# A change to a kernel

A Trainium2 kernel in Tile. Each change is traced through the code before it is run; then its result is given, and at the end why.

## The inputs

From the reference program:

~~~python
D_MODEL = 1024
BATCH = 1
SEQ = 256
DEPTH = 1
D_POOL = D_MODEL // 2
POOL_WINDOWS = (2, 4, 8, 16)
N_POOL_GROUPS = len(POOL_WINDOWS)
POOL_GROUP_DIM = D_POOL // N_POOL_GROUPS
V_HEAD_DIM = 64
N_HEADS = (D_MODEL // 2) // V_HEAD_DIM
D_ATTN = N_HEADS * V_HEAD_DIM
D_MIX = D_POOL + D_ATTN
QK_NOPE_DIM = 64
QK_ROPE_DIM = 32
QK_DIM = QK_NOPE_DIM + QK_ROPE_DIM
Q_LORA_RANK = D_MODEL // 4
KV_LORA_RANK = D_MODEL // 8
ROPE_THETA = 10000.0
Q_BLOCK = 128
D_IN_PROJ = D_POOL + Q_LORA_RANK + KV_LORA_RANK + QK_ROPE_DIM
N_EXPERTS = 32
TOP_K = 4
D_EXPERT = D_MODEL
SWIGLU_ALPHA = 1.702
SWIGLU_LIMIT = 7.0
MOE_BLOCK = 128
RMS_EPS = 1e-6
HEAD_DIM = 64
N_HEADS_2 = D_MODEL // HEAD_DIM
ML_HEADS = N_HEADS_2 // 4
FOX_HEADS = (N_HEADS_2 - ML_HEADS) // 2
MOBA_HEADS = N_HEADS_2 - ML_HEADS - FOX_HEADS
FOX_W = FOX_HEADS * HEAD_DIM
ML_W = ML_HEADS * HEAD_DIM
MOBA_W = MOBA_HEADS * HEAD_DIM
ML_CHUNK = 64
ML_CONV = 4
MOBA_BLOCK = 256
MOBA_TOPK = 3
ALIBI_MAX = 8.0
def setup_inputs(seed=0):
    out = dict(first_inputs(seed))
    for name, value in second_inputs(seed + 1).items():
        if name != "x":
            out[name + "_2"] = value
    return out
def setup_inputs(seed=0):
    import zlib
    import numpy as np
    out = dict(_drawn_inputs(seed))
    spreads = {}
    factors = {'b_gate_up': 8.0,
     'b_down': 8.0,
     'b_ada_2': 5.238,
     'norm1_g_2': 8.0,
     'norm2_g_2': 8.0,
     'fox_f_bias_2': 8.0,
     'fox_q_g_2': 8.0,
     'fox_k_g_2': 8.0,
     'ml_conv_b_2': 64.0,
     'ml_i_bias_2': 64.0,
     'ml_f_bias_2': 8.0,
     'ml_h_g_2': 53.041,
     'moba_q_g_2': 8.0,
     'moba_k_g_2': 8.0}
    for name, (base, spread) in spreads.items():
        noise = np.random.default_rng([zlib.crc32(name.encode()), seed]).standard_normal(out[name].shape)
        drawn = base * np.exp(spread * noise) if base else spread * noise
        out[name] = __import__('jax').numpy.asarray(drawn.astype(out[name].dtype))
    for name, factor in factors.items():
        out[name] = (out[name] * factor).astype(out[name].dtype)
    return out
~~~

## The kernel

This version passes the check below. Parts that the changes do not touch are left out, as marked.

~~~python
import math
from contextlib import contextmanager
import numpy as np
import concourse.bass as bass
import concourse.tile as tile
from concourse import mybir
from concourse._compat import with_exitstack
F32 = mybir.dt.float32
F32R = mybir.dt.float32r
BF = mybir.dt.bfloat16
I32 = mybir.dt.int32
U32 = mybir.dt.uint32
AF = mybir.ActivationFunctionType
OP = mybir.AluOpType
AX = mybir.AxisListType
PSUM = bass.MemoryType.PSUM
P = 128
T = 256
NT = 2
D = 1024
KD = 8
E = 32
CAP = 64
GRP = 4
OVF = 20
NH = 8
FOX, ML, MOBA = 6, 4, 6
FF = 2816
EPS = 1e-6
NEG = -1.0e30
# ... lines 31 to 41 stand in the diff
        ("g_final", 8), ("pool_scale", 4), ("b_pool", 4))
ROWS = ("b_router", "fox_f_bias_2", "ml_i_bias_2", "ml_f_bias_2")
COLS = {}
NVEC = 0
# ... lines 46 to 51 stand in the diff
    for name, n in VECS:
        v = arrays.pop(name).reshape(-1)
        if v.size == 64:
            v = np.concatenate([v, v])
        cols.append(v.reshape(n, P).T)
    rows = np.concatenate([arrays.pop(name).reshape(1, -1) for name in ROWS], axis=1)
    cols.append(np.repeat(rows, P, axis=0))
    cols.append(np.ascontiguousarray(arrays.pop("positions").reshape(NT, P).T).view(np.float32))
    arrays["vecs"] = np.ascontiguousarray(np.concatenate(cols, axis=1))
    arrays["w_router"] = np.ascontiguousarray(arrays["w_router"].reshape(KD, P, E).transpose(1, 0, 2))
    bias = arrays["b_gate_up"].reshape(E, 2, 2, 512).transpose(2, 0, 1, 3)
    arrays["bias"] = np.ascontiguousarray(np.repeat(bias[:, None], 2, axis=1).reshape(P, 2, 512))
    def block(name, k, nk, o, n):
# ... lines 65 to 76 stand in the diff
    return arrays
def specs():
    out = []
    def add(key, *src):
        out.append((key, src))
# ... lines 82 to 93 left out
    for g in HEAD:
        if g == "pool":
            add("w_pool", "w_pool", 0, 4, 0, P)
        elif g == "ada":
            ada(1)
        elif g < 2:
            add(("w_op", g), "w_out", 0, 4, g * 512, 512)
# ... lines 101 to 114 stand in the diff
            dn(e)
    off = {"fq": (0, 384), "fk": (384, 384), "fv": (768, 390), "mqk": (1158, 512), "mv": (1670, 256),
           "mo": (1926, 264), "bq": (2190, 384), "bk": (2574, 384), "bv": (2958, 384)}
    for g in PROJ:
        if isinstance(g, int):
# ... lines 120 to 134 left out
ADA = [(0, 2048, k, 1) for k in range(8)] + [(2048, 2048, k, 1) for k in range(8)] + [
    (4096, 1024, k, 2) for k in range(0, 8, 2)] + [(5120, 1024, k, 2) for k in range(0, 8, 2)]
# ... lines 137 to 143 stand in the diff
ASTEP = 2
QSTEP = (0, 1)
ADAT = (10, 11, 13, 15, 15, 15, 16, 17, 18, 20, 20, 20, 20)
F1 = 2
HT = 3
# ... lines 149 to 171 stand in the diff
        n = len(bb.instructions)
        yield
        last = {}
        info = mybir.DependencyInfo(mybir.DependencyClass.NoSync, mybir.DependencyReason.DATA)
        for i in bb.instructions[n:]:
            if i.engine in engines:
                if i.engine in last:
                    self.tc.add_manual_dep(i, last[i.engine], info, reason="ordered")
                last[i.engine] = i.name
    def nm(self, s):
        self.uid += 1
        return f"{s}_{self.uid}"
    def tl(self, pool, shape, tag, bufs=1, dt=F32):
        return pool.tile(shape, dt, name=self.nm(tag), tag=tag, bufs=bufs)
    def acc(self):
        return self.ps.tile([P, 512], F32, name=self.nm("acc"), tag="acc", bufs=4)
    def tr(self):
        return self.ps.tile([P, 512], F32, name=self.nm("tr"), tag="tr", bufs=4)
# ... lines 190 to 211 stand in the diff
                self.slots.remove(g)
            self.held_by[key] = got
            v = self.granule(got[0], len(got))[:shape[0], :n]
            if len(shape) == 3:
                v = v.rearrange("p (a b) -> p a b", a=shape[1])
# ... lines 217 to 225 stand in the diff
        if tag == "c":
            return self.ringp.tile([P, RING_W], dt, name=self.nm("cols"), tag=f"cols{i % 2}", bufs=1)
        return self.granule((SPL if tag == "s" else BIG)[i % (3 if tag == "s" else 2)])
    def big(self, shape, dt, tag="b"):
        n = 1
        for d in shape[1:]:
            n *= d
# ... lines 233 to 245 stand in the diff
        self.slots += self.held_by.pop(key)
        self.pump()
# ... lines 248 to 254 left out
    def mm(self, out, l, r, start, stop):
        self.nc.tensor.matmul(out, lhsT=l, rhs=r, start=start, stop=stop, skip_group_check=True)
# ... lines 257 to 262 left out
    def split(self, w, pool=None, gain=None, pin=False):
        nc = self.nc
        hi, lo = self.halves(w, self.pair() if pool is None else None, pool)
        if gain is None:
            i = nc.scalar.copy(hi, w)
            j = nc.vector.tensor_tensor(lo, w, hi, op=OP.subtract)
            if pin:
                self.tc.keep_in_program_order(i)
                self.tc.keep_in_program_order(j)
# ... lines 272 to 276 left out
    def halves(self, w, t, pool=None):
# ... lines 278 to 280 left out
        if pool is None:
            hi, lo = t[:, :n], t[:, RING_W // 2:RING_W // 2 + n]
# ... lines 283 to 317 left out
    def meansq(self, dst, src, n, scratch):
        self.nc.scalar.activation(scratch, src, AF.Square, bias=0.0, scale=1.0 / math.sqrt(n), accum_out=dst)
    def warm(self, n):
        p = self.tr()
        for i in range(n):
            self.nc.tensor.transpose(p[:, :P], self.ident, self.ident)
    def rows_T(self, src, nk, k0, tt, hi, lo):
        nc = self.nc
        for g in range(0, nk, 4):
            p = self.tr()
            for j in range(4):
                nc.tensor.transpose(p[:, j * P:(j + 1) * P], src[:, (g + j) * P:(g + j + 1) * P], self.ident)
            t = p.rearrange("p (a b) -> p a b", a=4)
            dh, dl = (d[:, k0 + g:k0 + g + 4, tt * P:(tt + 1) * P] for d in (hi, lo))
            nc.scalar.copy(dh, t)
            nc.vector.tensor_tensor(dl, t, dh, op=OP.subtract)
    def plan_loads(self):
        a, at = self.a, 0
        for key, src in specs():
            if src[0] == "moe":
                _, e, i, k, n = src
# ... lines 339 to 346 stand in the diff
                at += P * nk * n
                if nk == 1 and key == "w_kv_b" or (key[0] == "ada" and nk == 1):
                    w, shape = w.rearrange("(p b) -> p b", p=P), [P, n]
                    if key[0] == "ada":
# ... lines 351 to 353 left out
                self.plan(key, w, shape)
    def constants(self):
# ... lines 356 to 359 left out
        self.x = c.tile([P, NT, D], F32, name="x")
        xs = a["x"].rearrange("b (t p) d -> p (b t) d", p=P)
        for tt in range(NT):
            self.tc.keep_in_program_order(nc.sync.dma_start(self.x[:, tt, :], xs[:, tt, :]))
# ... lines 364 to 368 left out
        self.ident = c.tile([P, P], F32, name="ident")
        nc.gpsimd.memset(self.ident, 1.0)
        nc.gpsimd.affine_select(self.ident, self.ident, pattern=[[1, P]], compare_op=OP.is_equal, fill=0.0, base=0,
# ... lines 372 to 396 left out
    def constants3(self):
# ... lines 398 to 401 left out
        for q in range(4):
            r = slice(32 * q, 32 * q + 32)
            nc.gpsimd.tensor_copy(self.selb[r, q // 2, :], self.ident[r, r])
    def rope_tables(self, hp):
# ... lines 406 to 410 left out
        for i in range(16):
            g.tensor_scalar(ang[:, :, i], pf, float(np.float32(10000.0) ** np.float32(-i / 16.0)), None, op0=OP.mult)
# ... lines 413 to 441 left out
    def rope(self, hp, dst, src, tt, heads):
# ... lines 443 to 446 left out
        x1, x2 = src[:, :, 0:16], src[:, :, 16:32]
# ... lines 448 to 454 left out
    def attention(self, pool, n, scores, bias_of, val, scale, finish, bank, point, columns=False):
        nc = self.nc
        for h in range(0, n, 2):
# ... lines 458 to 479 left out
            for i in range(2):
                p = self.tr()
                for j in range(3):
                    nc.tensor.transpose(p[:, j * P:(j + 1) * P], s[:, i, j * P:(j + 1) * P], self.ident)
# ... lines 484 to 500 left out
            point(h, 2)
            finish(h, p[:, :T].rearrange("p (t h d) -> p t h d", t=2, h=2), r[:, :, :, None].to_broadcast([P, 2, 2, 64]))
# ... lines 503 to 509 stand in the diff
            scr = tl(hp, [P, D], "scr", 1, BF)
            self.route_tiles(hp)
# ... lines 512 to 516 left out
            wr = lambda k: self.split(self.chunk(("w_r", min(k, 4)))[:, k % 4 * (k > 3):][:, :2], hp, ga(k))
            ws = []
            with self.ordered(ET.Activation, ET.DVE, ET.PE):
# ... lines 520 to 523 left out
                for tt in range(NT):
                    self.meansq(ms[:, tt:tt + 1], self.x[:, tt, :], D, scr)
# ... lines 526 to 537 left out
            for k in range(0, KD, 2):
# ... lines 539 to 542 left out
                if k != 4:
                    self.release(("w_r", min(k, 4)))
# ... lines 545 to 555 left out
            for tt in range(NT):
# ... lines 557 to 561 left out
                for j in range(3):
                    nc.tensor.transpose(p[:, j * P:(j + 1) * P], lat[:, j * P:(j + 1) * P], self.ident)
# ... lines 564 to 570 left out
            wq = self.chunk("w_q_b")
            qT = self.big([96, NH, T], F32, "c")
            kT = self.big([96, NH, T], F32, "c")
            for tt in range(NT):
# ... lines 575 to 583 left out
                for h in range(0, NH, 4):
                    p = self.tr()
                    for j in range(4):
                        nc.tensor.transpose(p[:96, j * P:(j + 1) * P], q[:, h + j, :], self.ident)
                    nc.scalar.copy(qT[:, h:h + 4, tt * P:(tt + 1) * P], p[:96].rearrange("p (a b) -> p a b", a=4))
            self.release("w_q_b")
            wkv = self.chunk("w_kv_b").rearrange("p (h d) -> p h d", h=NH)
# ... lines 591 to 593 left out
            for tt in range(NT):
                nc.tensor.transpose(p[:96, tt * P:(tt + 1) * P], krz[:, tt, :], self.ident)
# ... lines 596 to 607 left out
            self.release("w_kv_b")
# ... lines 609 to 619 left out
            def flush():
                while late:
                    i, ya = late.pop()
                    q = self.tr()
                    for tt in range(NT):
                        nc.tensor.transpose(q[:, tt * P:(tt + 1) * P], ya[:, tt, :], self.ident)
# ... lines 626 to 629 left out
            def wsplit(k, n):
                if k < 4:
                    return self.split(self.chunk(("w_op", n))[:, k:k + 2, :], hp, self.vcol("g_out_pool", k, 2))
                w = self.chunk(("w_out", k))[:, :, n * 512:(n + 1) * 512]
# ... lines 634 to 645 left out
            def fill():
# ... lines 647 to 649 left out
                for n in range(2):
# ... lines 651 to 655 left out
                    self.release(("w_op", n))
# ... lines 657 to 661 left out
            def between(h, c):
# ... lines 663 to 669 left out
                if i == 3:
# ... lines 671 to 675 left out
                    self.release(("w_out", 4))
# ... lines 677 to 689 left out
            self.release(("w_out", 6))
            self.route(hp)
    def pool_setup(self, hp):
        nc, tl, a = self.nc, self.tl, self.a
# ... lines 694 to 700 left out
        for g, w in enumerate((2, 4, 8, 16)):
# ... lines 702 to 707 left out
            g_.tensor_tensor(mg[:, g, 144:272], mg[:, g, 0:P], self.ident, op=OP.subtract)
# ... lines 709 to 711 left out
            g_.tensor_tensor(mg[:, g, 0:P], mg[:, g, 0:P], self.ident, op=OP.subtract)
    def pool_in(self, hp, H, rx, gain):
        nc, tl = self.nc, self.tl
        pu = [self.acc(), self.acc()]
        for k in range(0, KD, 2):
            w = self.split(self.chunk(("w_u", k - k % 4))[:, k % 4:k % 4 + 2, :], hp, gain(k))
# ... lines 718 to 723 left out
        for tt in range(NT):
            nc.scalar.activation(u[:, tt, :], pu[tt], AF.Copy, scale=rx[:, tt:tt + 1])
        return u
    def pool_out(self, hp, u, Mh, Ml, ms):
        nc, tl, mg = self.nc, self.tl, self.mg
        w = self.chunk("w_pool")
# ... lines 730 to 749 left out
        self.release("w_pool")
        p = self.tr()
        for tt in range(NT):
# ... lines 753 to 767 left out
    def ada_step(self, n):
        nc = self.nc
        for i in range(self.adan, self.adan + n):
            o, m, k, nk = ADA[i]
            first, last = i in GRPS, i + 1 in GRPS
            w = self.chunk(("ada", i)).rearrange("p a (b c) -> p (a b) c", c=512)
            if MODE[i] == "d":
                for j in range(4):
# ... lines 776 to 780 left out
                    self.tc.keep_in_program_order(ins)
                if not first:
                    self.release(self.aacc[0])
                self.aacc = ("ada", i), w
                if not last:
# ... lines 786 to 789 left out
            if self.aacc and (last or MODE[i] == "p"):
# ... lines 791 to 795 left out
            for x, (key, w, cs) in enumerate(pieces):
                for j in range(4):
                    ins = nc.tensor.matmul(self.adap[32 * j:32 * j + 32, :], lhsT=cs[j].to_broadcast([P, 32]), rhs=w[:, j],
                                           start=self.adas, stop=last and x == len(pieces) - 1, skip_group_check=True,
                                           tile_position=(0, 32 * j))
                    if j == 0:
                        self.tc.keep_in_program_order(ins)
                self.adas = False
                self.release(key)
            if last:
# ... lines 806 to 809 left out
    def ada_finish(self, o, m):
# ... lines 811 to 813 left out
        for i in range(4):
            nc.tensor.transpose(p[:, i * P:(i + 1) * P], self.mr[:, i * P:(i + 1) * P], self.ident)
# ... lines 816 to 831 left out
    def rowbc(self, dst, colsl, scale=1.0):
        nc = self.nc
        for n in range(2):
            p = self.tr()
            for j in range(4):
                k = n * 4 + j
                self.mm(p[:, j * P:(j + 1) * P], colsl[:, k:k + 1].to_broadcast([P, P]), self.ident, True, True)
            nc.scalar.activation(dst[:, n * 512:(n + 1) * 512], p, AF.Copy, scale=scale)
    def route_tiles(self, hp):
        tl = self.tl
# ... lines 842 to 847 left out
    def route_setup(self, hp):
        c, tl = self.const, self.tl
        self.hh = self.big([P, NT, D], F32R, "c")
        self.hl = self.big([P, NT, D], F32R, "c")
        self.hT.append(tl(hp, [P, 1024], "wh", 3).rearrange("p (a b) -> p a b", a=4))
        self.lp = self.tr()
        self.G, self.rk, self.sel = (c.tile([P, NT, E], F32, name=n) for n in ("G", "rk", "sel"))
        self.rf = c.tile([P, NT], F32, name="rf")
    def route_part(self, tt, n, scr):
# ... lines 857 to 860 left out
        for j in range(4):
            nc.tensor.transpose(p[:, j * P:(j + 1) * P], x[:, j * P:(j + 1) * P], self.ident)
        self.meansq(self.hs[:, tt, n:n + 1], x, D, scr[:, sl])
# ... lines 864 to 869 left out
    def route_split(self, tt, n):
# ... lines 871 to 874 left out
        lo = nc.vector.tensor_tensor(self.hl[:, tt, sl], x, self.hh[:, tt, sl], op=OP.subtract)
        if n:
            self.tc.keep_in_program_order(hi)
            self.tc.keep_in_program_order(lo)
    def route(self, hp):
        nc, tl = self.nc, self.tl
        sel = self.sel
        lg, v8, i8, if8 = self.rt
        for tt in range(NT):
# ... lines 884 to 904 left out
    def gate_values(self, mp):
        nc, sel = self.nc, self.sel
        lg, v8 = self.rt[:2]
        ex = self.tl(mp, [P, NT, E], "ex")
        nv = self.tl(mp, [P, NT], "nv")
        gs = self.tl(mp, [P, NT], "gs")
        keep = self.tc.keep_in_program_order
        keep(nc.vector.tensor_scalar(nv, v8[:, :, 0], -1.0, None, op0=OP.mult))
        for tt in range(NT):
            keep(nc.scalar.activation(ex[:, tt, :], lg[:, tt, :], AF.Exp, bias=nv[:, tt:tt + 1], scale=1.0))
        for tt in range(NT):
# ... lines 916 to 918 left out
        for tt in range(NT):
            nc.vector.tensor_scalar(self.G[:, tt, :], ex[:, tt, :], gs[:, tt:tt + 1], None, op0=OP.mult)
    def counts(self, mp):
        nc = self.nc
        p = self.tr()
        for tt in range(NT):
            self.mm(p[:, 0:E], self.ones, self.sel[:, tt, :], tt == 0, tt == 1)
        cm = self.tl(mp, [P, 1], "cm")
        nc.vector.tensor_reduce(out=cm, in_=p[:, 0:E], axis=AX.X, op=OP.max)
        self.cmax = mp.tile([P, 1], I32, name="cmax")
        nc.vector.tensor_copy(self.cmax, cm)
        self.cnt = mp.tile([P, E], I32, name="cnt")
        nc.vector.tensor_copy(self.cnt, p[:, 0:E])
        self.Go = mp.tile([P, NT, E], F32, name="Go")
# ... lines 933 to 938 stand in the diff
            xg, ST, pend = {}, {}, {}
            PM = {}
            acts, turned = {}, {}
            def select(g):
                e0 = g * GRP
                Pm = tl(mp, [P, NT, GRP, CAP], "Pm", 1, F32R)
                for tt in range(NT):
                    nc.vector.tensor_tensor(Pm[:, tt], self.rk[:, tt, e0:e0 + GRP][:, :, None].to_broadcast([P, GRP, CAP]),
                                            self.iota_c[:, None, :].to_broadcast([P, GRP, CAP]), op=OP.is_equal)
                PM[g] = Pm
            def scale(g):
                rg = tl(mp, [P, GRP * CAP], "rg")
# ... lines 951 to 956 left out
            def part(g, p, k, i):
                src = (self.hh, self.hl)[i]
                for j in range(2):
                    for tt in range(NT):
                        self.mm(p[:, j * 256:(j + 1) * 256], src[:, tt, (k + j) * P:(k + j + 1) * P],
                                PM[g][:, tt].rearrange("p a b -> p (a b)"), i + j + tt == 0, i == 1 and tt == 1)
            def evac(g, p, k, rg):
                x = tl(mp, [P, 2, GRP * CAP], "xg", 4)
# ... lines 965 to 973 left out
            def gather_first():
# ... lines 975 to 983 left out
                self.gate_values(mp)
            def scat_T(g):
                s_ = tl(mp, [P, GRP, T], "ST", 1, F32R)
                for e in range(0, GRP, 2):
                    p = self.tr()
                    for j in range(2):
                        for tt in range(NT):
                            for s in range(2):
                                self.mm(p[64 * s:64 * s + 64, j * T + tt * P:j * T + (tt + 1) * P],
                                        PM[g][:, tt, e + j].bitcast(F32), self.ident, True, True)
                    nc.vector.tensor_copy(s_[:, e:e + 2, :], p.rearrange("p (a b) -> p a b", a=2))
                ST[g] = s_
            def gate_up(e, rg, hooks):
                g, i = divmod(e, GRP)
                pg, pu = self.acc(), self.acc()
                sb = tl(mp, [P, 2, CAP], "sb", 2, F32R)
                nc.gpsimd.tensor_copy(sb, self.selb[:, :, e:e + 1].to_broadcast([P, 2, CAP]))
# ... lines 1001 to 1014 stand in the diff
                        hooks[k]()
                acts[e] = self.swiglu(mp, pg, pu)
            def turn(e):
                act = acts.pop(e)
                p = self.tr()
                for j in range(4):
                    nc.tensor.transpose(p[:, j * P:(j + 1) * P], act[:, j * P:(j + 1) * P], self.ident)
                aT = turned[e] = tl(mp, [P, 4, P], "aT", 1)
                nc.scalar.activation(aT.rearrange("p a b -> p (a b)"), p, AF.Copy, scale=0.5)
                if e == E - 1:
                    self.tc.keep_in_program_order(self.table(6))
# ... lines 1026 to 1039 stand in the diff
                j = nc.vector.tensor_tensor(yl, pd, yh, op=OP.subtract)
                if e == E - 1:
# ... lines 1042 to 1048 stand in the diff
                    for w, hi, lo in self.pre:
                        keep(nc.scalar.copy(hi, w))
                pend[e] = yh, yl
            def scatter(e):
                g, i = divmod(e, GRP)
                ys = pend.pop(e)
                for tt in range(NT):
                    for s in range(2):
                        p = self.tr()
                        for j in range(2):
                            ins = nc.tensor.matmul(p, lhsT=ST[g][64 * s:64 * s + 64, i, tt * P:(tt + 1) * P],
                                                   rhs=ys[j][64 * s:64 * s + 64, :], start=j == 0, stop=j == 1)
                            self.tc.keep_in_program_order(ins)
                        d = self.x[:, tt, s * 512:(s + 1) * 512]
# ... lines 1063 to 1083 stand in the diff
                hooks = {}
                if e - 2 in pend:
# ... lines 1086 to 1092 left out
                if e == 0:
                    self.counts(mp)
                    self.late_constants()
# ... lines 1096 to 1101 stand in the diff
                    rg = scale(e // GRP + 1)
                if e in (OVF, E - 1):
                    turn(e)
                    scatter(e - 1)
                    if e // GRP not in ST:
                        scat_T(e // GRP)
# ... lines 1108 to 1115 stand in the diff
            self.y = self.granule(YAT).rearrange("p (a b) -> p a b", a=NT)
            self.s = self.const.tile([P, NT, 4], F32, name="sz")
            scr = tl(mp, [P, D], "sg", 1, BF)
            def sums(tt, h):
# ... lines 1120 to 1122 left out
                if tt and h:
                    nc.vector.tensor_tensor_reduce(out=scr[:, sl], in0=x[:, tt, sl], in1=x[:, tt, sl], scale=1.0 / D,
                                                   scalar=0.0, op0=OP.mult, op1=OP.add, accum_out=s[:, h:h + 1])
                else:
                    self.meansq(s[:, h:h + 1], x[:, tt, sl], D, scr[:, sl])
                self.meansq(s[:, 2 + h:3 + h], y[:, tt, sl], D, scr[:, sl])
# ... lines 1129 to 1132 left out
    def swiglu(self, mp, pg, pu):
        nc = self.nc
        gc = mp.tile([P, 512], F32, name=self.nm("gc"), tag="gc", bufs=1)
        sg = mp.tile([P, 512], F32, name=self.nm("sg"), tag="sg", bufs=1)
        uc = mp.tile([P, 512], F32, name=self.nm("uc"), tag="uc", bufs=1)
# ... lines 1138 to 1143 left out
    def overflow(self, mp, room):
        nc, tc, a = self.nc, self.tc, self.a
        wm = a["moe"]
        bg = a["b_gate_up"].rearrange("l e n -> (l e) n")
        def piece(src):
            w = mp.tile([P, 512], F32, name=self.nm("ow"), tag="Pm", bufs=1)
            nc.gpsimd.dma_start(w, src)
            return w
        def expert(e, tt, hT):
            pd = [self.acc(), self.acc()]
            for n in range(2):
                ps = [self.acc(), self.acc()]
# ... lines 1156 to 1163 stand in the diff
                    c = i * 1024 + n * 512
                    b = room[:, 1024 + 512 * i:1536 + 512 * i]
                    nc.gpsimd.dma_start(b, bg[e:e + 1, c:c + 512].to_broadcast([P, 512]))
                    nc.vector.tensor_tensor(b, ps[i], b, op=OP.add)
                    gu.append(b)
                act = self.swiglu(mp, gu[0], gu[1])
                p = self.tr()
                for j in range(4):
                    nc.tensor.transpose(p[:, j * P:(j + 1) * P], act[:, j * P:(j + 1) * P], self.ident)
                aT = mp.tile([P, 4, P], F32, name=self.nm("oT"), tag="aT", bufs=1)
# ... lines 1174 to 1181 stand in the diff
                nc.vector.scalar_tensor_tensor(d, pd[i], self.Go[:, tt, e:e + 1], d, op0=OP.mult, op1=OP.add)
        eng = [mybir.EngineType.PE, mybir.EngineType.Activation, mybir.EngineType.DVE, mybir.EngineType.Pool]
        m = nc.values_load(self.cmax[0:1, 0:1], engines=eng, min_val=0, max_val=T)
        with tc.If(m > CAP):
            for tt in range(NT):
                hT = room[:, :1024].rearrange("p (a b) -> p a b", a=KD)
                for g in range(0, KD, 4):
# ... lines 1189 to 1193 left out
                    for j in range(4):
                        nc.tensor.transpose(p[:, j * P:(j + 1) * P], h[:, j * P:(j + 1) * P], self.ident)
# ... lines 1196 to 1211 left out
    def row_scale(self, bp, r):
        nc = self.nc
        p = self.tr()
        for tt in range(NT):
            i = nc.tensor.matmul(p[:, tt * P:(tt + 1) * P], lhsT=r[:, tt:tt + 1].to_broadcast([P, P]), rhs=self.ident,
                                 start=True, stop=True)
            self.tc.keep_in_program_order(i)
# ... lines 1219 to 1221 left out
    def columns(self, x):
        ps = []
        for k in range(0, KD, 2):
            p = self.acc().rearrange("p (a b) -> p a b", a=2)
            for j in range(2):
                for tt in range(NT):
                    self.nc.tensor.transpose(p[:, j, tt * P:(tt + 1) * P], x[:, tt, (k + j) * P:(k + j + 1) * P], self.ident)
# ... lines 1229 to 1241 left out
    def block2(self):
        nc, x, tl = self.nc, self.x, self.tl
        with self.tc.tile_pool(name="bp", bufs=1, reuse_waits="tile") as bp:
# ... lines 1245 to 1255 left out
            low = lambda w, hi, lo: self.tc.keep_in_program_order(nc.vector.tensor_tensor(lo, w, hi, op=OP.subtract))
# ... lines 1257 to 1265 left out
            def rescale():
                for tt in range(NT):
                    i = nc.scalar.activation(x[:, tt, :], y[:, tt, :], AF.Copy, scale=r1[:, tt:tt + 1])
                    self.tc.keep_in_program_order(i)
            g2 = self.tl(bp, [P, D], "g2")
# ... lines 1271 to 1276 left out
            scr = tl(bp, [P, D], "scr", 1, BF)
            s = tl(bp, [P, NT, 2], "vy")
            v = tl(bp, [P, NT], "vx")
            for tt in range(NT):
                for h in range(2):
                    self.meansq(s[:, tt, h:h + 1], x[:, tt, h * 512:(h + 1) * 512], D, scr[:, :512])
# ... lines 1283 to 1289 left out
    def mixer(self, bp, Xh, Xl, g2, rescale):
        nc, x = self.nc, self.x
        def tl(shape, tag, bufs=1, dt=F32):
            return self.tl(bp, shape, tag, bufs, dt)
        def proj(name, n, p):
            for h in range(2):
                w = self.chunk((name, h))
                for q in range(2):
# ... lines 1298 to 1303 left out
                    if q:
                        self.release((name, h))
                    yield
        def xs(name, n):
            p = [self.acc(), self.acc()]
            for _ in proj(name, n, p):
                pass
            return p
        def take(gen, n):
            for _ in range(n):
                next(gen, None)
        def heads(p, out, gain):
# ... lines 1316 to 1325 left out
            def transposed():
                for tt in range(NT):
                    q = self.tr()
                    for j in range(3):
                        nc.tensor.transpose(q[:, j * P:(j + 1) * P], sq[:, tt, j * P:(j + 1) * P], self.ident)
# ... lines 1331 to 1338 left out
        def to_Y(k, y, gain=None):
            p = self.tr()
            for tt in range(NT):
                nc.tensor.transpose(p[:, tt * P:(tt + 1) * P], y[:, tt, :], self.ident)
# ... lines 1343 to 1353 left out
        fv = tl([P, NT, 384], "v")
# ... lines 1355 to 1357 left out
        def p_fv():
            p = xs("fv", 390)
            for tt in range(NT):
                nc.scalar.copy(fv[:, tt, :], p[tt][:, :384])
# ... lines 1362 to 1526 left out
        def fill2():
            t = None
            for name, dst, gain in (("bq", qT1, self.qg[:, 1:2]), ("bk", kT1, None), ("bv", None, None)):
                p = [self.acc(), self.acc()]
                for i, _ in enumerate(proj(name, 384, p)):
# ... lines 1532 to 1539 left out
        def slopes(n):
            if not al:
                al.append(tl([P, MOBA, T], "al"))
            for h in range(n, n + 2):
                i = nc.vector.scalar_tensor_tensor(al[0][:, h, :], self.dist, 2.0 ** (-8.0 * (h + 1) / MOBA), self.mask,
                                                   op0=OP.mult, op1=OP.add)
                self.tc.keep_in_program_order(i)
        def wo():
            po = [[self.acc(), self.acc()], [self.acc(), self.acc()]]
            ws = {}
            def prepare(k):
                ws[k] = self.split(self.chunk(("wo2", k - k % 2))[:, k % 2, :])
            def early(q):
                w = self.chunk(("fg", 0))
                self.pre.append(self.split(w[:, 4 * q:4 * q + 4, :], pin=True))
            def part(k, tt, n, last):
                l = (Yh[:, k, tt * P:(tt + 1) * P], Yl[:, k, tt * P:(tt + 1) * P])
                self.mm3(po[tt][n], l, [t[:, n * 512:(n + 1) * 512] for t in ws[k]], k == 0, last)
            def add(tt, n):
                d = self.x[:, tt, n * 512:(n + 1) * 512]
                t = tl([P, 512], "sq", 2)
                keep = self.tc.keep_in_program_order
                keep(nc.vector.tensor_tensor(t, po[tt][n], self.g1[0][:, n * 512:(n + 1) * 512], op=OP.mult))
                keep(nc.vector.tensor_tensor(d, t, d, op=OP.add))
            self.pre = []
            prepare(0)
            for k in range(KD - 2):
                prepare(k + 1)
                for n in range(2):
                    for tt in range(NT):
                        part(k, tt, n, False)
                    if n and k % 2:
                        self.release(("wo2", k - 1))
# ... lines 1573 to 1582 left out
            self.release(("wo2", KD - 2))
# ... lines 1584 to 1586 left out
        self.kept.add(YAT)
        self.pump()
        def ada():
            self.ada_to(next(self.adat))
            if self.adan >= 16 and not self.g1:
                self.g1.append(tl([P, D], "q4", 3))
# ... lines 1593 to 1640 left out
        self.tc.keep_in_program_order(self.table(6))
        flush()
        take(f3, 20)
    def ffn(self, bp, Xh, Xl, g2):
# ... lines 1645 to 1648 left out
        def up(b):
            ps = [self.tr(), self.tr()]
            for q in range(2):
                for i, key in enumerate((("fg", b), ("fu", b))):
                    w = self.chunk(key)
# ... lines 1654 to 1662 left out
            self.release(("fg", b))
            self.release(("fu", b))
# ... lines 1665 to 1675 left out
        def down(b):
            w = self.chunk(("fd", b))
# ... lines 1678 to 1686 left out
            self.release(("fd", b))
# ... lines 1688 to 1695 left out
        for tt in range(NT):
# ... lines 1697 to 1702 left out
                nc.sync.dma_start(self.out[0, tt * P:(tt + 1) * P, sl], d)
@with_exitstack
# ... lines 1705 to 1711 stand in the diff
    n.block2()
_OUTS = [((1, 256, 1024), "float32")]
def kernel(**inputs):
# ... lines 1715 to 1720 left out
    arrays, args = {}, {}
    for name, a in pack(inputs).items():
        arrays[f"in_{name}_dram"] = a
        args[name] = nc.dram_tensor(f"in_{name}_dram", a.shape, _mybir.dt.from_np(a.dtype), kind="ExternalInput").ap()
# ... lines 1725 to 1728 left out
    r = _run(nc, [arrays], core_ids=[0])
    return r.results[0]["out_0_dram"]
~~~

## The check

Each version is built for the chip and then run in the instruction-level simulator with its race detector on. The run must end, and the outputs must be finite and agree with the reference within bounds. A version can fail by a data race, a semaphore race, a deadlock, NaN or inf, wrong values, a read of memory that it has not written, or a refusal by the build. The simulator fills memory that was never written with NaN and refuses most reads of bytes that still belong to an earlier tile. Tile gives a tile its slot at its first write; tiles of one tag take their slots in the order in which the code first writes them, while other ready work may be reordered; a deadlock over slots is found when the kernel is built. The race detector takes semaphore waits and drains, with what follows from them, as order. Queue order serves between TensorE's matmuls and transposes, except in the row-tile case below; on another engine it does not order a compute instruction's write after an earlier compute instruction's read, whatever the distance. It also counts as data races, when nothing orders them, two engines on one PSUM bank and 32-partition quadrant, reads included; two matmuls from different row tiles of one tiling mode into one bank and quadrant; and two Pool instructions in which different Q7 cores both read or both write the same 16 partitions, the cores being counted from each operand's start partition. A wait on an engine's compute instruction covers its earlier compute instructions. Most reads of SBUF or PSUM bytes last written under another tensor's name are refused, padding included.

## Change 1, to the kernel above

~~~diff
--- before.py
+++ after.py
@@ -31,11 +31,12 @@
 MAGIC = 12582912.0
 TWO_PI = 2.0 * math.pi
 RING_W = 2048
-KEPT = (0, 1, 2, 3, 4, 5, 8)
-SPL = (6, 7, 12)
+KEPT = (0, 1, 2, 3, 6, 7, 4)
+SPL = (8, 9, 12)
 BIG = (10, 11)
-YAT = 9
-EXTRA = (16, 17, 18, 19, 20, 21) + BIG + (14, 15)
+YAT = 5
+FIRST = (0, 1, 2, 3, 6, 7, 8, 9, 4, 5, 12)
+EXTRA = (16, 17, 18, 19) + BIG + (22, 23, 20, 21)
 VECS = (("g_attn_norm", 8), ("g_q_a", 2), ("g_kv_a", 1), ("g_out_pool", 4), ("g_out_attn", 4), ("g_ffn_norm", 8),
         ("norm1_g_2", 8), ("norm2_g_2", 8), ("ml_conv_w_2", 16), ("ml_conv_b_2", 4), ("c_2", 8), ("ml_h_g_2", 2),
         ("b_ada_2", 48), ("fox_q_g_2", 1), ("fox_k_g_2", 1), ("moba_q_g_2", 1), ("moba_k_g_2", 1),
@@ -46,6 +47,10 @@
 for _n, _c in VECS:
     COLS[_n] = NVEC
     NVEC += _c
+def GU(e):
+    return 2 if e < 2 else 4
+def DN(e):
+    return 4 if e == 0 else 2 if e == E - 1 else KD
 def pack(inputs):
     arrays = {k: np.ascontiguousarray(v) for k, v in inputs.items()}
     cols = []
@@ -65,12 +70,13 @@
         w = arrays[name]
         w = w.reshape(-1, P, w.shape[-1])
         return w[k:k + nk, :, o:o + n].transpose(1, 0, 2)
-    moe = np.empty((E, 6, P, 2 * RING_W), np.float32)
-    wg, wd = arrays["w_gate_up"].reshape(E, 4, 2, P, 2 * D), arrays["w_down"].reshape(E, 2, 4, P, D)
-    moe[:, :4] = wg.transpose(0, 1, 3, 2, 4).reshape(E, 4, P, 4 * D)
-    moe[:, 4:] = wd.transpose(0, 1, 3, 2, 4).reshape(E, 2, P, 4 * D)
-    rest = [block(*src).reshape(-1) for _, src in specs() if len(src) == 5 and src[0] != "moe"]
-    for name in {src[0] for _, src in specs() if len(src) == 5 and src[0] != "moe"} | {"w_gate_up", "w_down"}:
+    moe = np.empty((E, 3, P, 4 * RING_W), np.float32)
+    wg, wd = arrays["w_gate_up"].reshape(E, 2, 4, P, 2 * D), arrays["w_down"].reshape(E, KD, P, D)
+    moe[:, :2] = wg.transpose(0, 1, 3, 2, 4).reshape(E, 2, P, 8 * D)
+    moe[:, 2] = wd.transpose(0, 2, 1, 3).reshape(E, P, 8 * D)
+    arrays["b_down"] = arrays["b_down"].reshape(E, 4, 256).transpose(1, 0, 2).reshape(P, 256)
+    rest = [block(*src).reshape(-1) for _, src in specs() if src[0] != "moe"]
+    for name in {src[0] for _, src in specs() if src[0] != "moe"} | {"w_gate_up", "w_down"}:
         arrays.pop(name, None)
     arrays["moe"] = moe
     arrays["rest"] = np.concatenate(rest)
@@ -101,14 +107,11 @@
         else:
             add(("w_out", g), "w_out", g, 2, 0, 1024)
     def dn(e):
-        n = 2 if e == E - 1 else 4
-        for k in range(0, KD, n):
-            add(("dn", e, k), "moe", e, 4 + k // 4, k % 4, n)
+        for k in range(0, KD, DN(e)):
+            add(("dn", e, k), "moe", e, 2, k, DN(e))
     for e in range(E):
-        for k in range(0, KD, 2):
-            add(("gu", e, k), "moe", e, k // 2, 0, 2)
-            if (e, k) == BD_AT:
-                add(("bd",), "b_down")
+        for k in range(0, KD, GU(e)):
+            add(("gu", e, k), "moe", e, k // 4, k % 4, GU(e))
         if e and e != OVF + 1:
             dn(e - 1)
         if e in (OVF, E - 1):
@@ -137,7 +140,7 @@
 HEAD = ('ada', 'ada', 'ada', 'pool', 'ada', 'ada', 'ada', 'ada', 'ada', 0, 1, 4, 6)
 W_R = ((0, 2), (2, 2), (4, 4))
 WARM = (14, 24)
-BD_AT = (9, 6)
+BD_AT = (2, 9)
 MODE = "ddddpppp" "pppppppp" "ddpp" "pppp"
 GRPS = (0, 8, 16, 20, 24)
 STEPS = (3, 2, 0, 0)
@@ -149,23 +152,21 @@
 W1 = (2, 0, 1, 1, 1, 1, 0, 0, 0)
 W2 = (1, 1, 1, 1, 1, 1, 2, 2, 1, 1, 2, 1)
 W3 = (2, 1, 2, 0, 1, 2, 2, 1, 2)
-LAST = ('gu', 31, 4)
+LAST = (('dn', 31, 0), ('fv', 0))
 SCAT_AT, TURN_AT = 1, 5
 class Net:
     def __init__(self, ctx, tc, a, out):
-        self.tc, self.nc, self.a, self.out = tc, tc.nc, a, out
+        self.ctx, self.tc, self.nc, self.a, self.out = ctx, tc, tc.nc, a, out
         self.const = ctx.enter_context(tc.tile_pool(name="const", bufs=1))
         self.ringp = ctx.enter_context(tc.tile_pool(name="ring", bufs=1))
         self.uid = 0
-        self.space = [None] * 7
-        self.phase(F32, 0, 1, 2, 3, 4)
-        self.phase(F32R, 5)
-        self.slots, self.held_by = sorted(KEPT + SPL + (YAT,)), {}
+        self.space = [self.ringp.tile([P, RING_W * 4], F32, name=f"ring{i}") for i in range(2)] + [None, None]
+        self.slots, self.held_by = list(FIRST), {}
         self.kept = set(KEPT)
         self.turn = {"s": 0, "b": 0, "c": 0}
         self.ps = ctx.enter_context(tc.tile_pool(name="ps", bufs=4, space=PSUM))
         self.loads, self.tiles = [], {}
-        self.issued = 0
+        self.issued, self.top = 0, 8
     @contextmanager
     def ordered(self, *engines):
         bb = self.nc.cur_bb.bb
@@ -190,22 +191,26 @@
     def plan(self, key, src, shape):
         self.loads.append((key, src, shape))
     def pick(self, n):
-        free = [g for g in self.slots if self.issued < self.last or g in self.kept]
-        if n == 1:
-            return free[:1]
+        last = self.issued >= self.last
+        free = [g for g in self.slots if n == 1 or g < self.top]
+        free = [g for g in free if g in self.kept or not last or (self.issued < self.rest and g not in SPL + BIG)]
         for i, g in enumerate(free):
-            if g ^ 1 in free[:i]:
-                return [g & ~1, g | 1]
+            run = [g // n * n + j for j in range(n)]
+            if all(j in free[:i + 1] for j in run):
+                return run
         return []
     def granule(self, g, n=1):
-        return self.space[g // 2][:, g % 2 * RING_W:(g % 2 + n) * RING_W]
+        t = self.space[g // 4]
+        if isinstance(t, list):
+            t, g = t[g % 4 // 2], g % 2
+        return t[:, g % 4 * RING_W:(g % 4 + n) * RING_W]
     def pump(self, upto=None):
         while self.issued < (upto or len(self.loads)):
             key, src, shape = self.loads[self.issued]
             n = 1
             for s in shape[1:]:
                 n *= s
-            got = self.pick(1 if n <= RING_W else 2)
+            got = self.pick(-(-n // RING_W))
             if not got:
                 return
             for g in got:
@@ -217,9 +222,6 @@
             self.tc.keep_in_program_order(self.nc.sync.dma_start(v, src))
             self.tiles[key] = v
             self.issued += 1
-    def phase(self, dt, *which):
-        for i in which:
-            self.space[i] = self.ringp.tile([P, RING_W * 2], dt, name=self.nm("ring"), tag=f"ring{i}", bufs=1)
     def next_of(self, tag, dt=F32R):
         i = self.turn[tag]
         self.turn[tag] = i + 1
@@ -233,13 +235,16 @@
         t = self.next_of(tag, dt)[:shape[0], :n]
         return t.rearrange("p (a b) -> p a b", a=shape[1])
     def deepen(self, ep):
-        self.phase(F32, 5)
+        self.delta(F32)
         self.slots.remove(12)
-        self.space += [ep.tile([P, 2 * RING_W], F32, name=f"extra{i}") for i in range(4)]
+        self.top = 24
+        self.space[4:] = [ep.tile([P, 4 * RING_W], F32, name=f"extra{i}") for i in range(2)][::-1]
         self.slots += EXTRA
         self.pump()
+    def delta(self, dt):
+        self.space[2] = self.dp.tile([P, 4 * RING_W], dt, name=self.nm("delta"), tag="delta", bufs=1)
     def borrow(self, pool, dt):
-        self.space[6] = pool.tile([P, RING_W], dt, name=self.nm("ring"))
+        self.space[3] = pool.tile([P, RING_W], dt, name=self.nm("ring"))
     def chunk(self, key):
         return self.tiles[key]
     def release(self, key):
@@ -339,8 +344,6 @@
                 m = 2048 if key[0] == "gu" else 1024
                 w = a["moe"][e, i][:, k * m:(k + n) * m].rearrange("p (a b) -> p a b", a=n)
                 self.plan(key, w, [P, n, m])
-            elif len(src) == 1:
-                self.plan(key, a["b_down"].rearrange("l e n -> (l e) n"), [E, D])
             else:
                 _, _, nk, _, n = src
                 w = a["rest"][at:at + P * nk * n]
@@ -503,7 +506,9 @@
     def head(self):
         nc, c = self.nc, self.const
         tl = self.tl
-        with self.tc.tile_pool(name="hp", bufs=1, reuse_waits="tile") as hp:
+        with self.tc.tile_pool(name="dh", bufs=1, reuse_waits="tile") as dh, \
+                self.tc.tile_pool(name="hp", bufs=1, reuse_waits="tile") as hp:
+            self.space[2] = [dh.tile([P, 2 * RING_W], dt, name=n) for dt, n in ((F32, "dlow"), (F32R, "dbig"))]
             self.borrow(hp, F32)
             self.pump()
             self.ada_setup()
@@ -933,6 +938,7 @@
         nc.vector.scalar_tensor_tensor(self.Go, self.rk, float(CAP) + 0.5, self.G, op0=OP.is_gt, op1=OP.mult)
     def moe(self):
         nc, c, tl = self.nc, self.const, self.tl
+        self.dp = self.ctx.enter_context(self.tc.tile_pool(name="dp", bufs=1, reuse_waits="tile"))
         with self.tc.tile_pool(name="mp", bufs=1, reuse_waits="tile") as mp, \
                 self.tc.tile_pool(name="ep", bufs=1, side="right", reuse_waits="tile") as ep:
             self.deepen(ep)
@@ -1001,14 +1007,15 @@
                 for h, d in enumerate((pg, pu)):
                     self.mm(d, sb.rearrange("p a b -> p (a b)"), self.bgu[:, h, :], True, False)
                 for k in range(KD):
-                    w = self.chunk(("gu", e, k - k % 2))[:, k % 2]
+                    n = GU(e)
+                    w = self.chunk(("gu", e, k - k % n))[:, k % n]
                     for d, o in ((pg, 0), (pu, 1024)):
                         for s in range(2):
                             nc.tensor.matmul(d[64 * s:64 * s + 64, :], lhsT=xg[g, k - k % 2][:, k % 2, i * CAP:(i + 1) * CAP],
                                              rhs=w[:, o + s * 512:o + (s + 1) * 512], start=False, stop=k == KD - 1,
                                              skip_group_check=True)
-                    if k % 2:
-                        self.release(("gu", e, k - 1))
+                    if k % n == n - 1:
+                        self.release(("gu", e, k + 1 - n))
                     if rg is not None and k % 2:
                         gather(g + 1, rg, k - 1)
                     if k in hooks:
@@ -1026,14 +1033,14 @@
             def down(e):
                 aT = turned.pop(e)
                 pd = self.tr()
-                n = 2 if e == E - 1 else 4
+                n = DN(e)
                 for k in range(KD):
                     w = self.chunk(("dn", e, k - k % n))
                     for s in range(2):
                         nc.tensor.matmul(pd[64 * s:64 * s + 64, :], lhsT=aT[:, k % 4, (k // 4) * 64:(k // 4) * 64 + 64],
                                          rhs=w[:, k % n, s * 512:(s + 1) * 512], start=k == 0, stop=k == KD - 1,
                                          skip_group_check=True)
-                    if k % n == n - 1 and (e, k) != (OVF, KD - 1):
+                    if k % n == n - 1 and e != OVF:
                         self.release(("dn", e, k + 1 - n))
                 yh, yl = tl(mp, [P, 512], "gc", 1, F32R), tl(mp, [P, 512], "uc", 1, F32R)
                 i = nc.scalar.copy(yh, pd)
@@ -1042,7 +1049,7 @@
                     keep = self.tc.keep_in_program_order
                     keep(i)
                     keep(j)
-                    self.phase(F32R, 3, 5)
+                    self.delta(F32R)
                     w = self.chunk(("fv", 0))
                     self.pre = [(w[:, 2 * q:2 * q + 2, :], *self.halves(w[:, 2 * q:2 * q + 2, :], self.pair("bs"[q])))
                                 for q in range(2)]
@@ -1063,21 +1070,24 @@
                         ins = nc.vector.scalar_tensor_tensor(d, p, self.G[:, tt, e:e + 1], d, op0=OP.mult, op1=OP.add)
                         if e == E - 1:
                             self.tc.keep_in_program_order(ins)
+            bd = tl(mp, [P, 256], "bd")
             def b_down():
-                GT = tl(mp, [E, T], "Pm")
+                GT = tl(mp, [P, T], "Pm")
                 p = self.tr()
                 for tt in range(NT):
-                    nc.tensor.transpose(p[:E, tt * P:(tt + 1) * P], self.G[:, tt, :], self.ident)
-                nc.vector.tensor_copy(GT, p[:E, :T])
-                for tt in range(NT):
-                    for n in range(2):
-                        p = self.tr()
-                        i = nc.tensor.matmul(p, lhsT=GT[:, tt * P:(tt + 1) * P], rhs=self.chunk(("bd",))[:, n * 512:(n + 1) * 512], start=True,
-                                             stop=True)
+                    for q in range(4):
+                        nc.tensor.matmul(p[32 * q:32 * q + 32, tt * P:(tt + 1) * P], lhsT=self.G[:, tt, :], rhs=self.ident,
+                                         start=True, stop=True, skip_group_check=True, tile_position=(0, 32 * q))
+                nc.vector.tensor_copy(GT, p[:, :T])
+                for q in range(4):
+                    p = self.tr().rearrange("p (a b) -> p a b", a=NT)
+                    for tt in range(NT):
+                        i = nc.tensor.matmul(p[:, tt, :], lhsT=GT[32 * q:32 * q + 32, tt * P:(tt + 1) * P],
+                                             rhs=bd[32 * q:32 * q + 32, :], start=True, stop=True, skip_group_check=True,
+                                             tile_position=(32 * q, 0))
                         self.tc.keep_in_program_order(i)
-                        d = self.x[:, tt, n * 512:(n + 1) * 512]
-                        nc.vector.tensor_tensor(d, p, d, op=OP.add)
-                self.release(("bd",))
+                    d = self.x[:, :, q * 256:(q + 1) * 256]
+                    nc.vector.tensor_tensor(d, p, d, op=OP.add)
             gather_first()
             rg = None
             for e in range(E):
@@ -1096,6 +1106,8 @@
                 if e % GRP == 1 and e // GRP not in ST:
                     scat_T(e // GRP)
                 if e == BD_AT[0]:
+                    self.tc.keep_in_program_order(nc.sync.dma_start(bd, self.a["b_down"]))
+                if e == BD_AT[1]:
                     b_down()
                 if e % GRP == GRP - 2 and e // GRP + 1 < E // GRP:
                     select(e // GRP + 1)
@@ -1108,8 +1120,8 @@
                     down(e)
                 if e == OVF:
                     scatter(e)
-                    self.overflow(mp, self.granule(self.held_by["dn", e, 4][0], 2))
-                    self.release(("dn", e, 4))
+                    self.overflow(mp, self.granule(self.held_by["dn", e, 0][0], 4))
+                    self.release(("dn", e, 0))
                 if e == E - 3:
                     self.gF = self.big([P, 1, D], F32, "c")[:, 0]
                     self.rowbc(self.gF, self.vcol("g_final", 0, KD))
@@ -1156,8 +1168,8 @@
                 for k in range(KD):
                     for i in range(2):
                         c = i * 1024 + n * 512
-                        o = k % 2 * 2048 + c
-                        w = piece(wm[e, k // 2, :, o:o + 512])
+                        o = k % 4 * 2048 + c
+                        w = piece(wm[e, k // 4, :, o:o + 512])
                         self.mm(ps[i], hT[:, k, :], w, k == 0, k == KD - 1)
                 gu = []
                 for i in range(2):
@@ -1174,8 +1186,8 @@
                 nc.scalar.activation(aT.rearrange("p a b -> p (a b)"), p, AF.Copy, scale=0.5)
                 for k in range(4):
                     for i in range(2):
-                        c = k * 1024 + i * 512
-                        w = piece(wm[e, 4 + n, :, c:c + 512])
+                        c = (4 * n + k) * 1024 + i * 512
+                        w = piece(wm[e, 2, :, c:c + 512])
                         self.mm(pd[i], aT[:, k, :], w, n + k == 0, n == 1 and k == 3)
             for i in range(2):
                 d = self.x[:, tt, i * 512:(i + 1) * 512]
@@ -1705,7 +1717,7 @@
 def build(ctx, tc, a, out):
     n = Net(ctx, tc, a, out)
     n.plan_loads()
-    n.last = [l[0] for l in n.loads].index(LAST)
+    n.last, n.rest = ([l[0] for l in n.loads].index(key) for key in LAST)
     n.constants()
     n.head()
     n.moe()
~~~

### Trace

1. Hunks in order.
- Constants: new `KEPT`, `SPL`, `YAT`, `FIRST`, `EXTRA`; `GU`, `DN` give chunk depths.
- `pack`: `moe` becomes [E,3,P,8192]; `b_down` becomes [128,256].
- `specs`: chunks of `GU`/`DN` rows; no `bd` load. `BD_AT=(2,9)`; `LAST` a pair.
- `__init__`, `pick`, `granule`, `pump`: 4 granules per space tile, runs of 1, 2 or 4, `top`.
- `deepen`, `delta`, `borrow`, `head`, `moe`: pools `dh`, `dp`; space[2] is granules 8-11, space[3] granule 12.
- `gate_up`, `down`: releases; `delta(F32R)` at e=31.
- `b_down`: tile `bd`, column- and row-tiled matmuls, `tr` banks.
- `overflow`: 4-granule room, new indices. `build`: `last`, `rest`.

2. Granule map. `granule(8)` in head: list, `t[0]`, g=0; 9 gives `t[0]`, g=1; 10, 11 give `t[1]` (`dbig`, F32R, for `BIG`). Granule 12 is `space[3][:, 0:2048]`. With `top`=8 pairs stay in 0-7, so no run spans the list. `space[4:]` supplies 16-23. Every index resolves.

3. Layout. `gu` with e≥2, k=4: `moe[e,1][:, 0:8192]`, rows 4-7 of `wg.reshape(E,2,4,P,2D)`. With e=0, k=2: `moe[0,0][:, 4096:8192]`, rows 2-3. `dn` k: `[k*1024:(k+n)*1024]` of `moe[:,2]`, row k. Overflow: k=5 gives o=2048+c in block 1, row 5; `(4*n+k)*1024` is row 4n+k, matching activation columns n*512+k*128. All agree.

4. Does a 4-run always arrive before `chunk` asks? Loads have 2 granules for gu0, gu1, dn0, dn31 and 4 otherwise. After `deepen` the quads are 0-3, 4-7, 8-11, 16-19, 20-23. Order: gu0 (4 pairs), gu1 (4 pairs), dn0 (2 pairs): 20 granules, every slot. `pick` takes aligned pairs only. The list at `deepen` holds any free head slots, then 16-19, 10, 11, 22, 23, 20, 21; the release order of the head decides which pairs gu0 gets, and those lines are partly left out. Once gu0 and gu1 are released only dn0 holds two pairs, so at least three quads are free for gu(2,0), gu(2,4). In steady state expert e needs gu(e,0), gu(e,4), dn(e-1): three quads of five. At e=20 `dn,20,0` is held through `overflow` and released by `self.release(("dn", e, 0))`, the only key since DN=8. No missing key follows.

5. Do 8, 9 survive the change of tile? If head pumps had prefetched `moe` loads into 8 or 9 (views of `dlow`), these would be read in `moe` after `dh` closes. After head loads, gu0/gu1 need n=2, and `n == 1 or g < self.top` excludes 8, 9 while `top`=8. So MoE prefetch sits in 0-7 only, in permanent ring tiles. Closed by that filter.

6. Are `hh`, `hl` affected? `route_setup` takes them with tag "c": `ringp.tile(... tag=f"cols{i % 2}")`, outside `dh`. Untouched.

7. `delta(F32R)` at e=31 replaces space[2], `bufs=1`; its first write waits for release of the F32 `delta`. Does any load still held in 8-11 have readers behind that write? From `last` (dn,31,0) to `rest` (fv,0): allowed are `KEPT`, or anything outside `SPL + BIG` = 8, 9, 12, 10, 11. So dn31 avoids 8-11. Earlier loads (gu31, dn30) may sit there and are read before `down(31)` ends, provided dn30 is consumed earlier; load order has dn(30) before dn(31). From `rest` on only `KEPT` 0,1,2,3,6,7,4, all in the ring tiles; pairs (0,1), (2,3), (6,7) and single 4. dn31 in `ep` granules is read inside `moe`. dn31 may take pair (4,5), with 5=`YAT`; it is released in `down(31)` before `self.y = self.granule(YAT)`, and Tile orders the write after the reads within `ring1`. After `rest`, 5 is withheld until `self.kept.add(YAT)`, which then completes pair (4,5). Granule 12 after `moe` comes from `borrow` in left-out lines.

8. Later prefetch depth. fv is [P,4,390] =1560 elements, one granule; `self.chunk(("fv",0))` at the end of `down(31)` needs it issued. dn31's four pairs all issue by the releases; after them `pump` continues with singles in `KEPT`. Which names precede is fixed by `rest`: fv,0 is looked up by index, and the `PROJ` order is left out. Seven kept granules, with three pairs and one single, equal the old count (0-5, 8).

9. Space. Old permanent: six 16 KiB ring tiles (96), plus extra 64 in `moe`: 160 KiB. New: ring 64, delta 32, extra 64: 160 KiB. `bd` adds 256×4 = 1024 bytes. Head: 64 + `dh` 32 = 96, as before. `dp` opens after `dh` and `hp` close. The contents of `mp` are partly left out, so the total cannot be formed; growth is 1 KiB. `dp` enters `ctx` after `ps`, and closes first; `mp`, `bp` nest above it.

10. `bd`. Packed as `reshape(E,4,256).transpose(1,0,2)`: partition 32q+e holds columns 256q..256q+255 of expert e. Written by `nc.sync.dma_start(bd, ...)` at e=2, fp32 to fp32 with no cast, read at e=9. Written whole before read.

11. First matmuls in `b_down`. `lhsT=G[:, tt, :]` is K=128, M=32; `rhs=ident` N=128; output `p[32q:32q+32, tt*128:...]` = G transposed. `tile_position=(0,32q)` matches the output start, as the Trainium skill, "TensorE: Matmul & The Clock Gate", requires. Each is start and stop, so clearing bits of the bank harms no sum; the tt=0 data stays. All 128 partitions × 256 columns are written before `tensor_copy(GT, p[:, :T])`. `GT` at 1 KiB fits tag "Pm" (2 KiB); its first write waits for the readers of PM[2], the last of them `scat_T(2)`, which stands earlier at e=9 (`e % GRP == 1`). The old code had the same e=9, and `select(3)` comes at e=10, after GT's readers in program order. No slot cycle.

12. Second matmuls: a row-tile conflict? `tile_position=(32q,0)` with `GT[32q:..]` and `bd[32q:..]` both starting at 32q; K=32, M=128, N=256. The Trainium skill, "PSUM — Partial Sum Buffer", warns that different row tiles must not write one bank together. `p = self.tr()` is inside the q loop, so each row tile has its own tile; both tt share one row tile. Four live `tr` tiles rotate; a reused bank is written only after its VectorE reader, which waited on the earlier matmul, so two row tiles meeting in one bank are separated by a semaphore. Output `[128 tokens, tt, 256]` is added to `x[:, :, q*256:(q+1)*256]`, one PSUM input. Values: sum over e of G·b_down, correct columns.

13. Removed: `release(("bd",))` only steered slot bookkeeping; the `bd` ring load is replaced by `nc.sync.dma_start(bd, ...)`. Room: `granule(first, 4)` is 8192 wide; uses reach 2560, all written before read.

14. Weighing. No fault follows from the printed lines. The riskiest new access is the row-tiled write in `b_down`, closed by `p = self.tr().rearrange(...)` inside the q loop. Residual risks: the added 1 KiB and the slot order around `delta`. The forecast is a pass.

Verdict before the run: it passes the check (chance of passing: 66 in 100).

### Result

The version passed the check. It also gave the right result on a Trainium2 chip.

## Why change 1 passed

A near version failed with a data race:

~~~text
PsumBankConflict: PSUM bank conflict (core 0): PE WRITE(tr_395_2394) and the earlier PE WRITE(tr_395_2394) both use PSUM bank 3, partitions 0-31, and nothing orders them: the earlier instruction is PE instruction #1193 and engine PE is only synchronized with PE instructions through #1191. PSUM collision: two Tensor Engine matmuls from different row tiles (stationary operands at SBUF partitions 0 and 32, tiling mode 32x128) write the same PSUM bank quadrant (partitions 0-127 and 0-127) without ordering. The PE array runs different row tiles of one tiling mode concurrently; on trn2 this is NRT error 1004 (PSUM_COLLISION) at 4 or more fp32 columns per matmul and silently wrong sums at 1-2 colum [cut]
~~~

From that version to this one:

~~~diff
--- before.py
+++ after.py
@@ -1080,15 +1080,13 @@
                                          start=True, stop=True, skip_group_check=True, tile_position=(0, 32 * q))
                 nc.vector.tensor_copy(GT, p[:, :T])
-                for tt in range(NT):
-                    for n in range(2):
-                        p = self.tr()
-                        for j in range(2):
-                            q = 2 * n + j
-                            i = nc.tensor.matmul(p[:, j * 256:(j + 1) * 256], lhsT=GT[32 * q:32 * q + 32, tt * P:(tt + 1) * P],
-                                                 rhs=bd[32 * q:32 * q + 32, :], start=True, stop=True, skip_group_check=True,
-                                                 tile_position=(32 * q, 0))
-                            self.tc.keep_in_program_order(i)
-                        d = self.x[:, tt, n * 512:(n + 1) * 512]
-                        nc.vector.tensor_tensor(d, p, d, op=OP.add)
+                for q in range(4):
+                    p = self.tr().rearrange("p (a b) -> p a b", a=NT)
+                    for tt in range(NT):
+                        i = nc.tensor.matmul(p[:, tt, :], lhsT=GT[32 * q:32 * q + 32, tt * P:(tt + 1) * P],
+                                             rhs=bd[32 * q:32 * q + 32, :], start=True, stop=True, skip_group_check=True,
+                                             tile_position=(32 * q, 0))
+                        self.tc.keep_in_program_order(i)
+                    d = self.x[:, :, q * 256:(q + 1) * 256]
+                    nc.vector.tensor_tensor(d, p, d, op=OP.add)
             gather_first()
             rg = None
~~~

The most fragile place is the second set of matmuls in `b_down`. Each q reads `GT[32 * q:32 * q + 32, ...]` and `bd[32 * q:32 * q + 32, :]` at `tile_position=(32 * q, 0)`, so each q is a different row tile, and each writes all 128 PSUM partitions.

The rule comes from the Trainium skill, "PSUM — Partial Sum Buffer": different row tiles cannot access one bank at the same time, and software must order them. The message states the same rule, so the two agree.

The line that keeps it is `p = self.tr().rearrange("p (a b) -> p a b", a=NT)` inside `for q in range(4)`. One tile, 2 × 256 fp32 columns or one 2 KiB bank, takes only the two `tt` matmuls of a single row tile, and queue order serves for those.

The near version took `p = self.tr()` outside `for j in range(2)`, with `q = 2 * n + j`. For n=0, q=0 and q=1 wrote columns 0-255 and 256-511 of one tile. That matches the message: both writes on `tr_395_2394`, bank 3, stationary operands at partitions 0 and 32. Disjoint columns and `keep_in_program_order` gave no completion wait. At 256 columns per matmul the message predicts error 1004; no chip run of that version is shown.

The trace in hindsight. Step 12 decided it, with the right rule and the right line. The count "20 granules, every slot" in step 4 stands: `FIRST` (11) less granule 12 plus `EXTRA` (10) gives the 20 slots 0-11 and 16-23. Steps 4, 7 and 8 are false on dn31: `DN(E - 1)` is 2, so each chunk has 2 × 1024 = `RING_W` elements, and `pick(-(-n // RING_W))` asks for one granule. The four loads of dn31 are four single granules, not four pairs, and the one that may take `YAT` takes 5 alone. The forecast did not turn on this, since a single granule is easier to place than a pair. Steps 4, 7, 8 and 9 rested partly on left-out lines: head releases, `borrow`, the `PROJ` order, the contents of `mp`. The pass settles both open doubts: the added 1 KiB fits, and the slot order around `delta` builds without deadlock.

To carry over. When a change gives matmuls different row positions in `tile_position`, find where the PSUM tile is allocated relative to the loop over the row index: row tiles of one tiling mode that write the same quadrants need a bank each, unless a wait or an explicit drain orders them, since disjoint columns of one bank and queue order do not separate them.
